# A change to a kernel

A Trainium2 kernel in Tile for eight cores. Each change is traced through the code before it is run; then its result is given, and at the end why.

## The inputs

From the reference program:

~~~python
D_MODEL = 1024
BATCH = 1
SEQ = 2048
DEPTH = 1
HG_HEADS = 8
HG_DK = 128
HG_DV = D_MODEL // HG_HEADS
HG_CHUNK = 64
RET_HEADS = 8
RET_DV = D_MODEL // RET_HEADS
RET_DK = RET_DV // 2
RET_CHUNK = 128
ROPE_BASE = 10000.0
EPS = 1e-6
HG_Q = HG_HEADS * HG_DK
HG_V = HG_HEADS * HG_DV
RET_Q = RET_HEADS * RET_DK
RET_V = RET_HEADS * RET_DV
SPLITS = [HG_Q, HG_Q, HG_V, HG_V, RET_Q, RET_Q, RET_V, RET_V, D_MODEL, D_MODEL]
D_IN = sum(SPLITS)
kernel_name = "hybrid_hgrn2_retention_gated_block"
_drawn_inputs = setup_float32
def setup_float32(seed: int = 0) -> dict:
    key = jax.random.key(0)
    ks = jax.random.split(key, 12)
    f32 = jnp.float32
    x = jax.random.normal(ks[0], (BATCH, SEQ, D_MODEL), f32)
    c = jax.random.normal(ks[1], (BATCH, D_MODEL), f32)
    norm_g = 1.0 + 0.05 * jax.random.normal(ks[2], (DEPTH, D_MODEL), f32)
    w_ada = 0.5 * D_MODEL ** -0.5 * jax.random.normal(ks[3], (DEPTH, D_MODEL, 3 * D_MODEL), f32)
    b_ada = 0.02 * jax.random.normal(ks[4], (DEPTH, 3 * D_MODEL), f32)
    w_in = D_MODEL ** -0.5 * jax.random.normal(ks[5], (DEPTH, D_MODEL, D_IN), f32)
    hg_lb_logits = 0.5 * jax.random.normal(ks[6], (DEPTH + 1, HG_Q), f32)
    hg_norm_g = 1.0 + 0.05 * jax.random.normal(ks[7], (DEPTH, HG_V), f32)
    ret_norm_g = 1.0 + 0.05 * jax.random.normal(ks[8], (DEPTH, RET_V), f32)
    w_out = D_MODEL ** -0.5 * jax.random.normal(ks[9], (DEPTH, D_MODEL, D_MODEL), f32)
    final_g = 1.0 + 0.05 * jax.random.normal(ks[10], (D_MODEL,), f32)
    return {"x": x, "c": c, "norm_g": norm_g, "w_ada": w_ada, "b_ada": b_ada,
            "w_in": w_in, "hg_lb_logits": hg_lb_logits, "hg_norm_g": hg_norm_g,
            "ret_norm_g": ret_norm_g, "w_out": w_out, "final_g": final_g}
def setup_float32(seed=0):
    import zlib
    import numpy as np
    out = dict(_drawn_inputs(seed))
    spreads = {}
    factors = {'norm_g': 4.096, 'b_ada': 3.833, 'hg_lb_logits': 8.0, 'hg_norm_g': 8.0, 'ret_norm_g': 8.0}
    for name, (base, spread) in spreads.items():
        noise = np.random.default_rng([zlib.crc32(name.encode()), seed]).standard_normal(out[name].shape)
        drawn = base * np.exp(spread * noise) if base else spread * noise
        out[name] = __import__('jax').numpy.asarray(drawn.astype(out[name].dtype))
    for name, factor in factors.items():
        out[name] = (out[name] * factor).astype(out[name].dtype)
    return out
def setup_inputs():
    return {k: jnp.asarray(v).astype(jnp.bfloat16) for k, v in setup_float32(0).items()}
~~~

## The kernel

This version passes the check below.

~~~python
import numpy as np
import ml_dtypes
import concourse.bass as bass
from concourse import mybir
BF = mybir.dt.bfloat16
F32 = mybir.dt.float32
U16 = mybir.dt.uint16
A = mybir.AluOpType
AF = mybir.ActivationFunctionType
D, L, P = 1024, 2048, 128
NB, CB = 4, 4
EPS = 1e-6
GROUP = [list(range(8))]
LEVELS = (1, 2, 4, 8, 16, 32, 64)
def input_shard_spec():
    return {"c": (None, ("core_a", "core_b", "hbm")), "w_ada": (None, ("core_a", "core_b", "hbm"), None)}
def _tables():
    pos = np.arange(L, dtype=np.float64)
    inv = 1.0 / (10000.0 ** np.linspace(0.0, 1.0, 32))
    ang = pos[:, None] * inv[None, :]
    cs = np.stack([np.cos(ang), np.sin(ang)])
    cs = cs.reshape(2, 16, P, 32).transpose(2, 0, 1, 3)
    rot = np.zeros((8, P, 2, 16, 2, 32))
    gam = np.zeros((8, P, 1), np.float32)
    i = np.arange(P, dtype=np.float64)
    for h in range(8):
        g = 1.0 - 2.0 ** (-5.0 - h)
        rot[h, :, :, :, 0, :] = cs * (g ** (i + 1))[:, None, None, None]
        rot[h, :, :, :, 1, :] = cs * (g ** -(i + 1) * 64.0 ** -0.5)[:, None, None, None]
        gam[h] = g ** 128
    s = np.arange(P)[:, None]
    masks = np.zeros((P, 7 * 64 + P + P), np.uint16)
    for li, c in enumerate(LEVELS):
        t = np.array([u for u in range(P) if (u // c) % 2 == 1])[None, :]
        masks[:, li * 64:(li + 1) * 64] = (s // (2 * c) == t // (2 * c)) & ((s // c) % 2 == 0)
    masks[:, 448:448 + P] = np.eye(P)
    masks[:, 448 + P:] = s <= np.arange(P)[None, :]
    return (rot.reshape(8, P, 2048).astype(ml_dtypes.bfloat16), gam, masks,
            np.eye(P).astype(ml_dtypes.bfloat16))
def kernel(tc, ins, outs):
    nc = tc.nc
    ET = mybir.EngineType
    with tc.manual_schedule(engines={ET.PE, ET.DVE, ET.Activation, ET.Pool, ET.SP}):
        _kernel(tc, nc, ins, outs[0])
def _kernel(tc, nc, ins, out):
    V, S, G, T = nc.vector, nc.scalar, nc.gpsimd, nc.tensor
    rot_np, gam_np, mask_np, eye_np = _tables()
    rot_d = nc.inline_tensor(rot_np, name="rot_tab")
    gam_d = nc.inline_tensor(gam_np, name="gam_tab")
    mask_d = nc.inline_tensor(mask_np, name="mask_tab")
    eye_d = nc.inline_tensor(eye_np, name="eye_tab")
    with tc.sbuf_pool(name="const", bufs=1) as cp, \
            tc.sbuf_pool(name="work", bufs=2) as wp, \
            tc.psum_pool(name="psum", bufs=2) as pp:
        def ptile(tag, shape=(P, 512), dt=F32, bufs=2):
            return pp.tile(list(shape), dt, tag=tag, name=tag, bufs=bufs)
        def const(name, shape, dt=BF):
            return cp.tile(list(shape), dt, name=name)
        eye = const("eye", [P, P])
        rows = const("rows", [34, P])
        xt = [const(f"xt{j}", [P, D]) for j in range(2)]
        wada = const("wada", [P, 3 * D])
        W = const("W", [P, 8, 1152])
        wout = const("wout", [P, 8, D])
        rot = const("rot", [P, 2, 16, 64])
        gam = const("gam", [P, 1], F32)
        masks = const("masks", [P, 704], U16)
        gnrm = const("gnrm", [P, 2, P])
        fing = const("fing", [P, D])
        mhalf = const("mhalf", [P, 16], F32)
        ones = const("ones", [P, P])
        warm = const("warm", [P, 512])
        mall = const("mall", [P, 8, 16], F32)
        gall = const("gall", [P, 8, 8], F32)
        hTp = [const(f"hTp{j}", [P, 2, 8, 8, 64]) for j in range(2)]
        hT = [hTp[b // 2][:, b % 2] for b in range(NB)]
        mrecv = [const(f"mrecv{j}", [P, 8, P]) for j in range(2)]
        orecv = [const(f"orecv{j}", [P, 8, D]) for j in range(2)]
        csl32 = const("csl32", [P, 3], F32)
        csl = const("csl", [P, 1])
        ccol = const("ccol", [P, 1])
        S.dma_start(out=ccol[:], in_=ins["c"].rearrange("o p -> p o"))
        V.memset(mhalf[:], -0.5)
        S.activation(csl32[:, 2:3], mhalf[:, 0:1], AF.Sigmoid)
        S.dma_start(out=wada[:, 0:2048], in_=ins["w_ada"][0, :, 0:2048])
        pid = nc.sync.partition_id()
        SP = nc.sync
        def load_x(j, h):
            SP.dma_start(out=xt[j][64 * h:64 * h + 64, :],
                         in_=ins["x"][0, bass.ds(pid * 64 + 512 * (2 * j + h), 64), :])
        wi = ins["w_in"][0].rearrange("(k p) n -> p k n", p=P)
        def loadw(dst, src, n):
            SP.dma_start(out=W[:, :, dst:dst + n], in_=wi[:, :, bass.ds(pid * n + src, n)])
        def hold(ap):
            V.memset(ap, 0.0)
        load_x(0, 0)
        load_x(0, 1)
        SP.dma_start(out=eye[:], in_=eye_d[:, :])
        loadw(128, 1024, 128)
        SP.dma_start(out=rows[0:24, :], in_=ins["b_ada"].rearrange("o (k p) -> (o k) p", p=P))
        SP.dma_start(out=rows[24:32, :], in_=ins["norm_g"].rearrange("o (k p) -> (o k) p", p=P))
        SP.dma_start(out=rows[32:34, :], in_=ins["hg_lb_logits"][:, bass.ds(pid * 128, 128)])
        loadw(0, 0, 128)
        loadw(256, 2048, 128)
        SP.dma_start(out=wada[:, 2048:3072], in_=ins["w_ada"][0, :, 2048:3072])
        V.memset(warm[:], 0.0)
        V.memset(ones[:], 1.0)
        def dummy(n):
            pw = ptile("st", bufs=1)
            for _ in range(n):
                T.matmul(pw[:], ones[:], warm[:], start=True, stop=True)
        dummy(8)
        S.activation(csl32[:, 0:1], ccol[:], AF.Sigmoid)
        V.tensor_tensor(csl[:], ccol[:], csl32[:, 0:1], A.mult)
        mpart = const("mpart", [P, 24], F32)
        amod = const("amod", [P, 24], F32)
        gate = const("gate", [P, D])
        snd = [const(f"snd{b}", [P, 8, 64]) for b in range(NB)]
        xsq = const("xsq", [P, D])
        xn = [const(f"xn{j}", [P, D]) for j in range(2)]
        xr = const("xr", [P, 8], F32)
        pt = ptile("tr", (P, 1024), BF, 1)
        cc_box = tc.collective(replica_groups=GROUP, sems=15, stream="all",
                               shared_outs=[mall[:], gall[:]] + hT + [t[:] for t in mrecv] + [t[:] for t in orecv])
        cc = cc_box.__enter__()
        def bcast(i, dst, src, pat, kw="repeat"):
            inc = cc.remote_dma_broadcast_einops(dst, src, remote_sem=cc.sems[i], **{kw: pat})
            cc.wait_inc(cc.sems[i], inc, acquire=[dst])
        RP, HP, AP_ = "R p f -> S p R f", "R p k f -> S p k R f", "R p S f -> S p R f"
        pm = ptile("proj")
        for n in range(16):
            T.matmul(pm[:, n:n + 1], wada[:, 128 * n:128 * n + 128], csl[:], start=True, stop=True)
        V.tensor_copy(mpart[:, 0:16], pm[:, 0:16])
        dummy(9)
        bcast(0, mall[:], mpart[:, 0:16], RP)
        def xnorm(j):
            S.activation(xsq[:, 0:640], xt[j][:, 0:640], AF.Square, accum_out=xr[:, 4 * j:4 * j + 1])
            V.tensor_tensor(xsq[:, 640:1024], xt[j][:, 640:1024], xt[j][:, 640:1024], A.mult)
            V.tensor_reduce(xr[:, 4 * j + 1:4 * j + 2], xsq[:, 640:1024], mybir.AxisListType.X, A.add)
        def xscale(j):
            G.tensor_tensor(xr[:, 4 * j + 2:4 * j + 3], xr[:, 4 * j:4 * j + 1], xr[:, 4 * j + 1:4 * j + 2], A.add)
            G.tensor_scalar(xr[:, 4 * j + 2:4 * j + 3], xr[:, 4 * j + 2:4 * j + 3], 1.0 / D, EPS, A.mult, A.add)
            G.tensor_tensor(xr[:, 4 * j + 3:4 * j + 4], xr[:, 4 * j + 2:4 * j + 3], mhalf[:, 0:1], A.pow)
        def xmul(j):
            for h in range(2):
                V.tensor_scalar(xn[j][:, 512 * h:512 * h + 512], xt[j][:, 512 * h:512 * h + 512], xr[:, 4 * j + 3:4 * j + 4], None, A.mult)
        def xtrans(j):
            res = []
            for g in range(2):
                px = ptile("lev", (P, 512), BF)
                for k in range(4):
                    T.transpose(px[:, 128 * k:128 * k + 128], xn[j][:, 512 * g + 128 * k:512 * g + 128 * k + 128], eye[:])
                res.append(px[:].rearrange("p (k h i) -> p k h i", k=4, h=2))
            return res
        cols = const("cols", [P, 34], F32)
        lb = const("lb", [P, 4], F32)
        xnorm(0)
        xscale(0)
        T.transpose(pt[:, 0:34], rows[:], eye[0:34, 0:34])
        V.tensor_copy(cols[:], pt[:, 0:34])
        xmul(0)
        px0 = xtrans(0)
        V.tensor_copy(snd[0][:, 0:4], px0[0][:, :, 0, :])
        bcast(1, hT[0][:, 0:4], snd[0][:, 0:4], HP)
        S.copy(snd[0][:, 4:8], px0[1][:, :, 0, :])
        bcast(2, hT[0][:, 4:8], snd[0][:, 4:8], HP)
        V.tensor_reduce(amod[:, 0:16], mall[:].rearrange("p r f -> p f r"), mybir.AxisListType.X, A.add)
        V.tensor_tensor(amod[:, 0:16], amod[:, 0:16], cols[:, 0:16], A.add)
        V.scalar_tensor_tensor(amod[:, 8:16], amod[:, 8:16], 1.0, cols[:, 24:32], A.add, A.mult)
        for g in range(2):
            S.copy(snd[1][:, 4 * g:4 * g + 4], px0[g][:, :, 1, :])
        hold(W[0:1, 0, 384:385])
        loadw(384, 4096, 64)
        loadw(448, 4608, 64)
        loadw(512, 5120, 128)
        load_x(1, 0)
        load_x(1, 1)
        SP.dma_start(out=masks[:], in_=mask_d[:, :])
        V.tensor_tensor(lb[:, 0:1], cols[:, 32:33], cols[:, 33:34], A.subtract)
        S.activation(lb[:, 1:2], lb[:, 0:1], AF.Sigmoid)
        S.activation(lb[:, 2:3], lb[:, 0:1], AF.Sigmoid, scale=-1.0)
        G.tensor_scalar(lb[:, 3:4], lb[:, 2:3], -1.0, None, A.mult)
        pmg = ptile("o")
        for n in range(8):
            T.matmul(pmg[:, n:n + 1], wada[:, 2048 + 128 * n:2176 + 128 * n], csl[:], start=True, stop=True)
        dummy(8)
        Asb = [const(f"Asb{i}", [P, CB, P]) for i in range(2)]
        qkr = [const(f"qkr{i}", [P, CB, 192]) for i in range(2)]
        for i in range(2):
            G.memset(Asb[i][:], 0.0)
            G.memset(qkr[i][:], 0.0)
        ofin = [const(f"ofin{j}", [P, D]) for j in range(2)]
        pending = []
        hooks = {}
        def defer(n, fn):
            pending.append([n, fn])
        def tick():
            for it in pending:
                it[0] -= 1
            ready = [it for it in pending if it[0] <= 0]
            pending[:] = [it for it in pending if it[0] > 0]
            for _, fn in ready:
                fn()
        def flush():
            while pending:
                tick()
        st = [dict() for _ in range(NB)]
        def projT(b, col):
            ps = ptile("proj")
            o4 = ps[:].rearrange("p (r i c) -> p c r i", r=2, c=CB)
            for k in range(8):
                T.matmul(o4, W[:, k, col:col + 128],
                         hT[b][:, k].rearrange("p (c r) i -> p c r i", r=2), start=(k == 0), stop=(k == 7))
                if k == 3:
                    tick()
                    yield None
            tick()
            yield ps
        def projN(b, c, lo, hi):
            ps = ptile("proj")
            for k in range(8):
                T.matmul(ps[:, 0:hi - lo], hT[b][:, k].rearrange("p r i -> p (r i)")[:, 128 * c:128 * c + 128],
                         W[:, k, lo:hi], start=(k == 0), stop=(k == 7))
                if k == 3:
                    tick()
                    yield None
            tick()
            yield ps
        def gen_qf(b):
            d = st[b]
            for ps in projT(b, 128):
                if ps is None:
                    yield
            sg = wp.tile([P, 512], F32, name="sg", bufs=1)
            S.activation(sg[:], ps[:], AF.Sigmoid)
            d["f"] = f = wp.tile([P, P, CB], F32, name="f")
            d["kk"] = kk = wp.tile([P, P, CB], BF, name="kk")
            d["Tf"] = Tf = [f[:]]
            d["Tb"] = Tb = []
            G.tensor_scalar(f[:].rearrange("p t c -> p (t c)"), sg[:], lb[:, 2:3], lb[:, 1:2], A.mult, A.add)
            n = P
            for _ in range(7):
                n //= 2
                tf = wp.tile([P, n, CB], F32, name=f"tf{n}", bufs=(2 if n == 1 else 1))
                pr = Tf[-1].rearrange("p (n two) c -> p n two c", two=2)
                G.tensor_tensor(tf[:], pr[:, :, 0, :], pr[:, :, 1, :], A.mult)
                Tf.append(tf[:])
            defer(1, lambda: V.tensor_scalar(kk[:].rearrange("p t c -> p (t c)"), sg[:], lb[:, 3:4], lb[:, 2:3], A.mult, A.add))
            def tbcopy(i):
                def go():
                    tb = wp.tile([P, P >> i, CB], BF, name=f"tb{P >> i}")
                    S.copy(tb[:], Tf[i])
                    Tb.append(tb[:])
                return go
            for i in range(7):
                defer(2 + i, tbcopy(i))
            yield
            for ps in projT(b, 0):
                if ps is None:
                    yield
            sq = wp.tile([P, 512], BF, name="sq", bufs=1)
            S.activation(sq[:], ps[:], AF.Sigmoid)
            d["q"] = q = wp.tile([P, P, CB], BF, name="q")
            defer(1, lambda: V.tensor_tensor(q[:].rearrange("p t c -> p (t c)"), ps[:], sq[:], A.mult))
            yield
        def gen_v(b):
            d = st[b]
            d["vv"] = vv = wp.tile([P, CB, 384], BF, name="vv")
            m1 = wp.tile([P, CB, 2, 2, 32], BF, name="m1", bufs=1)
            m2 = wp.tile([P, CB, 2, 2, 32], BF, name="m2", bufs=1)
            qkr_ = qkr[b % 2]
            qk = vv[:, :, 128:256].rearrange("p c (a h d) -> p c a h d", a=2, h=2)
            rv_ = qkr_[:, :, 0:128].rearrange("p c (a h d) -> p c a h d", a=2, h=2)
            def rotary(c0):
                cc = slice(c0, c0 + 2)
                for hh in range(2):
                    cs = [rot[:, w, CB * b + c0:CB * b + c0 + 2, :].rearrange("p c (a d) -> p c a d", a=2) for w in range(2)]
                    G.tensor_tensor(m1[:, cc, :, hh, :], qk[:, cc, :, hh, :], cs[0], A.mult)
                    G.tensor_tensor(m2[:, cc, :, hh, :], qk[:, cc, :, hh, :], cs[1], A.mult)
                G.tensor_tensor(rv_[:, cc, :, 0, :], m1[:, cc, :, 0, :], m2[:, cc, :, 1, :], A.subtract)
                G.tensor_tensor(rv_[:, cc, :, 1, :], m1[:, cc, :, 1, :], m2[:, cc, :, 0, :], A.add)
            for c in range(CB):
                for ps in projN(b, c, 256, 640):
                    if ps is None:
                        yield
                S.copy(vv[:, c, :], ps[:, 0:384])
                if c % 2:
                    rotary(c - 1)
                yield
        def gen_g(b):
            d = st[b]
            sz = wp.tile([P, CB, 512], BF, name="sz", bufs=1)
            zz = wp.tile([P, CB, 256], BF, name="zz", bufs=1)
            d["gg"] = gg = wp.tile([P, CB, 256], BF, name="gg")
            def mult_z(c, ps):
                return lambda: V.tensor_tensor(zz[:, c, :], ps[:, 0:256], sz[:, c, 0:256], A.mult)
            def mult_g(c):
                cc = slice(c - 1, c + 1)
                return lambda: V.tensor_tensor(gg[:, cc], zz[:, cc], sz[:, cc, 256:512], A.mult)
            for c in range(CB):
                for ps in projN(b, c, 640, 1152):
                    if ps is None:
                        yield
                S.activation(sz[:, c, :], ps[:], AF.Sigmoid)
                defer(1, mult_z(c, ps))
                if c % 2:
                    cc = slice(c - 1, c + 1)
                    G.tensor_tensor(sz[:, cc, 256:512], sz[:, cc, 256:512],
                                    gnrm[:].rearrange("p a e -> p (a e)").unsqueeze(1).to_broadcast([P, 2, 256]), A.mult)
                    defer(3, mult_g(c))
                yield
        def gen_att(b):
            d = st[b]
            q, kk, Tf, Tb, vv = d["q"], d["kk"], d["Tf"], d["Tb"], d["vv"]
            qf = q[:].rearrange("p t c -> p (t c)")
            Ab = Asb[b % 2]
            qkr_ = qkr[b % 2]
            qkT = wp.tile([P, CB, 2, P], BF, name="qkT", bufs=1)
            sc = wp.tile([P, CB, P], BF, name="sc", bufs=1)
            kt = wp.tile([P, CB, P], BF, name="kt", bufs=1)
            def ret_t():
                pq = ptile("tr", (P, 1024), BF, 1)
                for c in range(CB):
                    T.transpose(pq[:, 256 * c:256 * c + 128], qkr_[:, c, 0:128], eye[:])
                    T.transpose(pq[:, 256 * c + 128:256 * c + 256], qkr_[:, c, 64:192], eye[:])
                S.copy(qkT[:].rearrange("p c a t -> p (c a t)"), pq[:])
            def ret_s():
                pscr = ptile("lev")
                for c in range(CB):
                    T.matmul(pscr[:, 128 * c:128 * c + 128], qkT[:, c, 1, :], qkT[:, c, 0, :], start=True, stop=True)
                V.tensor_tensor(sc[:], pscr[:].rearrange("p (c t) -> p c t", c=CB),
                                masks[:, 576:704].unsqueeze(1).to_broadcast([P, CB, P]), A.mult)
            def ret_u():
                pst = ptile("st", bufs=1)
                for c in range(CB):
                    T.matmul(pst[:, 128 * c:128 * c + 128], qkr_[:, c, 64:192], vv[:, c, 256:384], start=True, stop=True)
                d["R"] = Rn = wp.tile([P, CB, P], F32, name="Rn")
                d["Rb"] = Rb = wp.tile([P, CB, P], BF, name="Rb")
                for c in range(CB):
                    prev = Rn[:, c - 1] if c else (st[b - 1]["R"][:, CB - 1] if b else None)
                    if prev is None:
                        V.tensor_copy(Rn[:, 0], pst[:, 0:128])
                    else:
                        V.scalar_tensor_tensor(Rn[:, c], prev, gam[:, 0:1], pst[:, 128 * c:128 * c + 128], A.mult, A.add)
                S.activation(Rb[:], Rn[:], AF.Copy, scale=gam[:, 0:1])
            def intra(lhs, vo):
                po = ptile("o")
                for c in range(CB):
                    T.matmul(po[:, 128 * c:128 * c + 128], lhs(c), vv[:, c, vo:vo + 128], start=(c == 0), stop=False,
                             skip_group_check=True)
                return po
            def inter(po, lhs, key):
                for c in range(CB):
                    if b or c:
                        T.matmul(po[:, 128 * c:128 * c + 128], lhs(c), d[key][:, c - 1] if c else st[b - 1][key][:, CB - 1],
                                 start=False, stop=(c == CB - 1), skip_group_check=True)
            def norms(a, po, step=CB):
                for c0 in range(0, CB, step):
                    cs = slice(c0, c0 + step)
                    for c in range(c0, c0 + step):
                        S.activation(junk[:], po[:, 128 * c:128 * c + 128], AF.Square, accum_out=ss[:, a, c:c + 1])
                    G.tensor_scalar(ss[:, a, cs], ss[:, a, cs], 1.0 / P, EPS, A.mult, A.add)
                    G.tensor_tensor(rs[:, a, cs], ss[:, a, cs], mhalf[:, 0:step], A.pow)
            def gated(a, po):
                for c in range(CB):
                    V.scalar_tensor_tensor(m_[:, a, c, :], po[:, 128 * c:128 * c + 128], rs[:, a, c:c + 1],
                                           d["gg"][:, c, 128 * a:128 * a + 128], A.mult, A.mult)
            ss = wp.tile([P, 2, CB], F32, name="ss")
            rs = wp.tile([P, 2, CB], F32, name="rs")
            junk = wp.tile([P, P], BF, name="junk")
            m_ = wp.tile([P, 2, CB, P], BF, name="m_")
            pd = ptile("lev")
            for c in range(CB):
                T.matmul(pd[:, 128 * c:128 * c + 128], kk[:, :, c], q[:, :, c], start=True, stop=True)
            V.tensor_tensor(qf, qf, Tb[0].rearrange("p t c -> p (t c)"), A.mult)
            V.copy_predicated(Ab[:], masks[:, 448:576].unsqueeze(1).to_broadcast([P, CB, P]),
                              pd[:].rearrange("p (c t) -> p c t", c=CB))
            yield 1
            if b:
                send_m(b - 1)
            for li, c2 in enumerate(LEVELS):
                qv = q[:].rearrange("p (n two w) c -> p n two w c", two=2, w=c2)
                kv = kk[:].rearrange("p (n two w) c -> p n two w c", two=2, w=c2)
                nb = 64 // c2
                pl_ = ptile("lev")
                for c in range(CB):
                    T.matmul(pl_[:, 64 * c:64 * c + 64].rearrange("p (n w) -> p n w", w=c2),
                             kk[:, :, c], qv[:, :, 1, :, c], start=True, stop=True)
                tbv = Tb[li].rearrange("p (n two) c -> p n two c", two=2)
                for dst, src in ((qv[:, :, 1], tbv[:, :, 0, :]), (kv[:, :, 0], tbv[:, :, 1, :])):
                    V.tensor_tensor(dst, dst, src.unsqueeze(2).to_broadcast([P, nb, c2, CB]), A.mult)
                Av = Ab[:].rearrange("p c (n two w) -> p c n two w", two=2, w=c2)
                if c2 == 64 or c2 == 1:
                    ov = Av[:, :, 0, 1, :] if c2 == 64 else Av[:, :, :, 1, 0]
                    V.copy_predicated(ov, masks[:, 64 * li:64 * li + 64].unsqueeze(1).to_broadcast([P, CB, 64]),
                                      pl_[:, 0:256].rearrange("p (c t) -> p c t", c=CB))
                else:
                    V.copy_predicated(
                        Av[:, :, :, 1, :],
                        masks[:, 64 * li:64 * li + 64].rearrange("p (n w) -> p n w", w=c2).unsqueeze(1).to_broadcast([P, CB, nb, c2]),
                        pl_[:, 0:256].rearrange("p (c n w) -> p c n w", c=CB, w=c2))
                yield 1
                if li == 2:
                    ret_t()
                    yield 0.5
                if li == 3:
                    ret_s()
                    yield 0.5
                if li == 4:
                    ret_u()
                    yield 1.5
                if li == 6:
                    poB = intra(lambda c: sc[:, c, :], 256)
                    inter(poB, lambda c: qkT[:, c, 0, :], "Rb")
                    norms(1, poB)
                    yield 0.5
            pk = ptile("tr", (P, 1024), BF, 1)
            for c in range(CB):
                T.transpose(pk[:, 128 * c:128 * c + 128], kk[:, :, c], eye[:])
            S.copy(kt[:].rearrange("p c d -> p (c d)"), pk[:, 0:512])
            yield 1.5
            pst = ptile("st", bufs=1)
            for c in range(CB):
                T.matmul(pst[:, 128 * c:128 * c + 128], kt[:, c, :], vv[:, c, 0:128], start=True, stop=True)
            d["S"] = Sn = wp.tile([P, CB, P], F32, name="Sn")
            d["Sb"] = Sb = wp.tile([P, CB, P], BF, name="Sb")
            for c in range(CB - (b == NB - 1)):
                prev = Sn[:, c - 1] if c else (st[b - 1]["S"][:, CB - 1] if b else None)
                if prev is None:
                    V.tensor_copy(Sn[:, 0], pst[:, 0:128])
                else:
                    V.scalar_tensor_tensor(Sn[:, c], prev, Tf[7][:, 0, c:c + 1], pst[:, 128 * c:128 * c + 128], A.mult, A.add)
            S.copy(Sb[:, 0:CB - 1], Sn[:, 0:CB - 1])
            if b < NB - 1:
                S.copy(Sb[:, CB - 1], Sn[:, CB - 1])
            yield 1
            poA = intra(lambda c: Ab[:, c, :], 0)
            yield 1.5
            inter(poA, lambda c: q[:, :, c], "Sb")
            norms(0, poA, 2)
            if b == NB - 1:
                hooks["norms"]()
            yield 1
            if b == NB - 1:
                flush()
            gated(1, poB)
            yield 1.5
            for h in range(2):
                for c in (2 * h, 2 * h + 1):
                    V.scalar_tensor_tensor(m_[:, 0, c, :], poA[:, 128 * c:128 * c + 128], rs[:, 0, c:c + 1],
                                           d["gg"][:, c, 0:128], A.mult, A.mult)
                V.tensor_tensor(m_[:, 0, 2 * h:2 * h + 2], m_[:, 0, 2 * h:2 * h + 2], m_[:, 1, 2 * h:2 * h + 2], A.add)
            d["m_"] = m_
            if b == NB - 1:
                yield 1.5
                send_m(b)
        def send_m(b):
            m_ = st[b]["m_"]
            pmt = ptile("tr", (P, 1024), BF, 1)
            mT = wp.tile([P, 512], BF, name="mT")
            for c in range(CB):
                T.transpose(pmt[:, 128 * c:128 * c + 128], m_[:, 0, c, :], eye[:])
            S.copy(mT[:], pmt[:, 0:512])
            if b == NB - 1:
                hooks["trans"]()
            mdst = mrecv[b // 2][:, :, 64 * (b % 2):64 * (b % 2) + 64]
            bcast(7 + b, mdst, mT[:].rearrange("p (s f) -> p s f", s=8), AP_, "rearrange")
            if b == NB - 1:
                hooks["sent"]()
        def fin_state(blocks, sem):
            j = blocks[0] // 2
            lo, hi = 64 * (blocks[0] % 2), 64 * (blocks[-1] % 2) + 64
            return dict(j=j, lo=lo, hi=hi, blocks=blocks, sem=sem, of=ofin[j], orv=orecv[j][lo:hi],
                        fs=wp.tile([P, 4], F32, name="fs", bufs=3), py=[None, None])
        def fin_mm(F):
            j, hi = F["j"], F["hi"]
            for hh in range(2):
                F["py"][hh] = py = ptile("proj")
                T.matmul(py[0:hi], eye[:, 0:hi], xt[j][:, 512 * hh:512 * hh + 512], start=True, stop=False)
                for k in range(8):
                    T.matmul(py[0:hi], mrecv[j][:, k, 0:hi], wout[:, k, 512 * hh:512 * hh + 512], start=False, stop=(k == 7))
                    if k == 3:
                        tick()
                        yield None
                tick()
                yield hh
        def fin_sq(F, hh):
            lo, hi = F["lo"], F["hi"]
            junk = wp.tile([P, 512], BF, name="fj", bufs=1)
            S.activation(junk[lo:hi], F["py"][hh][lo:hi], AF.Square, accum_out=F["fs"][lo:hi, hh:hh + 1])
        def fin_rstd(F, E):
            lo, hi, fs = F["lo"], F["hi"], F["fs"]
            E.tensor_tensor(fs[lo:hi, 2:3], fs[lo:hi, 0:1], fs[lo:hi, 1:2], A.add)
            E.tensor_scalar(fs[lo:hi, 2:3], fs[lo:hi, 2:3], 1.0 / D, EPS, A.mult, A.add)
            G.tensor_tensor(fs[lo:hi, 3:4], fs[lo:hi, 2:3], mhalf[lo:hi, 0:1], A.pow)
        def fin_scale(F, hh):
            lo, hi = F["lo"], F["hi"]
            cs = slice(512 * hh, 512 * hh + 512)
            V.scalar_tensor_tensor(F["of"][lo:hi, cs], F["py"][hh][lo:hi], F["fs"][lo:hi, 3:4], fing[lo:hi, cs], A.mult, A.mult)
        def fin_send(F):
            lo, hi, j = F["lo"], F["hi"], F["j"]
            bcast(F["sem"], F["orv"], F["of"][lo:hi], RP)
            for b in F["blocks"]:
                SP.dma_start(out=out[0, 512 * b:512 * b + 512, :].rearrange("(r i) d -> i r d", i=64),
                             in_=orecv[j][64 * (b % 2):64 * (b % 2) + 64, :, :])
        def gen_fin_early(blocks, sem):
            F = fin_state(blocks, sem)
            lo, hi, of = F["lo"], F["hi"], F["of"]
            yb = wp.tile([P, D], F32, name="yb", bufs=1)
            for hh in fin_mm(F):
                if hh is not None:
                    fin_sq(F, hh)
                    S.copy(yb[lo:hi, 512 * hh:512 * hh + 512], F["py"][hh][lo:hi])
                yield
            fin_rstd(F, G)
            def scale(hh):
                cs = slice(512 * hh, 512 * hh + 512)
                return lambda: S.activation(of[lo:hi, cs], yb[lo:hi, cs], AF.Copy, scale=F["fs"][lo:hi, 3:4])
            def finish():
                V.tensor_tensor(of[lo:hi], of[lo:hi], fing[lo:hi], A.mult)
                fin_send(F)
            defer(2, scale(0))
            defer(2, scale(1))
            defer(3, finish)
        def run(*gens):
            for g in gens:
                for _ in g:
                    pass
            flush()
        def chain(*gens):
            for g in gens:
                yield from g
        def merge(a, b, scale=1.0):
            acc = 0.5
            for w in a:
                acc += w * scale
                if acc < 1.0:
                    tick()
                while acc >= 1.0:
                    if next(b, tick) is tick:
                        tick()
                    acc -= 1.0
            for _ in b:
                pass
            flush()
        for k in range(8):
            if k % 3 == 2:
                S.activation(hT[0][:, k], hT[0][:, k], AF.Identity, bias=amod[:, k:k + 1], scale=amod[:, 8 + k:9 + k])
            else:
                V.tensor_scalar(hT[0][:, k], hT[0][:, k], amod[:, 8 + k:9 + k], amod[:, k:k + 1], A.mult, A.add)
        def affine(b):
            for k in range(8):
                V.tensor_scalar(snd[b][:, k, :], snd[b][:, k, :], amod[:, 8 + k:9 + k], amod[:, k:k + 1], A.mult, A.add)
            bcast(b + 2, hT[b], snd[b][:], HP)
        affine(1)
        hold(W[0:1, 0, 640:641])
        SP.dma_start(out=rot[:].rearrange("p a b c -> p (a b c)"), in_=rot_d[bass.ds(pid, 1), :, :].rearrange("o p f -> (o p) f"))
        SP.dma_start(out=gam[:], in_=gam_d[bass.ds(pid, 1), :, :].rearrange("o p f -> (o p) f"))
        loadw(640, 3072, 128)
        loadw(768, 6144, 128)
        loadw(896, 7168, 128)
        loadw(1024, 8192, 128)
        SP.dma_start(out=gnrm[:, 0, :], in_=ins["hg_norm_g"][:, bass.ds(pid * 128, 128)].to_broadcast([P, P]))
        SP.dma_start(out=gnrm[:, 1, :], in_=ins["ret_norm_g"][:, bass.ds(pid * 128, 128)].to_broadcast([P, P]))
        SP.dma_start(out=wout[:], in_=ins["w_out"][0].rearrange("(k p) n -> p k n", p=P))
        SP.dma_start(out=fing[:], in_=ins["final_g"].rearrange("(o n) -> o n", o=1).to_broadcast([P, D]))
        V.tensor_copy(mpart[:, 16:24], pmg[:, 0:8])
        bcast(6, gall[:], mpart[:, 16:24], RP)
        def gen_x1():
            yield
            yield
            yield
            xnorm(1)
            xscale(1)
            yield
            yield
            yield
            V.tensor_reduce(amod[:, 16:24], gall[:].rearrange("p r f -> p f r"), mybir.AxisListType.X, A.add)
            V.tensor_tensor(amod[:, 16:24], amod[:, 16:24], cols[:, 16:24], A.add)
            xmul(1)
            yield
            yield
            px1 = xtrans(1)
            for g in range(2):
                for h in range(2):
                    S.copy(snd[2 + h][:, 4 * g:4 * g + 4], px1[g][:, :, h, :])
            yield
            yield
            affine(2)
            affine(3)
        def gen_gate():
            yield
            dg = xsq[:].rearrange("p (k e) -> p k e", k=8)
            for k in range(8):
                V.tensor_scalar(dg[:, k], eye[:], amod[:, 16 + k:17 + k], None, A.mult)
            yield
            yield
            yield
            for h in range(2):
                pg = ptile("o")
                for k in range(4):
                    T.matmul(pg[:, 128 * k:128 * k + 128], ones[:], dg[:, 4 * h + k], start=True, stop=True)
                S.copy(gate[:, 512 * h:512 * h + 512], pg[:])
        def both(a, b):
            for _ in a:
                next(b, None)
                yield
            for _ in b:
                yield
        run(both(chain(gen_qf(0), gen_v(0)), gen_x1()))
        def gen_wout():
            for k in range(8):
                V.tensor_tensor(wout[:, k, :], wout[:, k, :], gate[:], A.mult)
                yield
                yield
        merge(gen_att(0), both(chain(gen_qf(1), gen_g(0), gen_v(1)), gen_gate()), 1.03)
        merge(gen_att(1), both(chain(gen_qf(2), gen_g(1), gen_v(2)), gen_wout()), 1.03)
        merge(gen_att(2), chain(gen_qf(3), gen_g(2), gen_fin_early([0, 1], 11), gen_v(3)), 1.25)
        F2 = fin_state([2], 12)
        hooks["norms"] = lambda: (dummy(12), fin_sq(F2, 0), fin_sq(F2, 1), fin_rstd(F2, G))
        hooks["trans"] = lambda: (dummy(5), fin_scale(F2, 0), fin_scale(F2, 1))
        hooks["sent"] = lambda: fin_send(F2)
        merge(gen_att(3), chain(gen_g(3), fin_mm(F2)), 0.9)
        F3 = fin_state([3], 13)
        for hh in fin_mm(F3):
            if hh is not None:
                fin_sq(F3, hh)
        fin_rstd(F3, V)
        lo, hi = F3["lo"], F3["hi"]
        for hh in range(2):
            cs = slice(512 * hh, 512 * hh + 512)
            fin_scale(F3, hh)
            bcast(13 + hh, F3["orv"][:, :, cs], F3["of"][lo:hi, cs], RP)
        for hh in range(2):
            cs = slice(512 * hh, 512 * hh + 512)
            SP.dma_start(out=out[0, 1536:2048, cs].rearrange("(r i) d -> i r d", i=64), in_=F3["orv"][:, :, cs])
        cc_box.__exit__(None, None, None)
~~~

## The check

Each version is built for the chip and then run in the instruction-level simulator with its race detector on. The run must end, and the outputs must be finite and agree with the reference within bounds. A version can fail by a data race, a semaphore race, a deadlock, NaN or inf, wrong values, a read of memory that it has not written, or a refusal by the build. The simulator fills memory that was never written with NaN and refuses most reads of bytes that still belong to an earlier tile. Tile gives a tile its slot at its first write; tiles of one tag take their slots in the order in which the code first writes them, while other ready work may be reordered; a deadlock over slots is found when the kernel is built.

## Change 1, to the kernel above

~~~diff
--- before.py
+++ after.py
@@ -57,7 +57,7 @@
         def const(name, shape, dt=BF):
             return cp.tile(list(shape), dt, name=name)
         eye = const("eye", [P, P])
-        rows = const("rows", [34, P])
+        rows = const("rows", [42, P])
         xt = [const(f"xt{j}", [P, D]) for j in range(2)]
         wada = const("wada", [P, 3 * D])
         W = const("W", [P, 8, 1152])
@@ -100,6 +100,7 @@
         SP.dma_start(out=rows[0:24, :], in_=ins["b_ada"].rearrange("o (k p) -> (o k) p", p=P))
         SP.dma_start(out=rows[24:32, :], in_=ins["norm_g"].rearrange("o (k p) -> (o k) p", p=P))
         SP.dma_start(out=rows[32:34, :], in_=ins["hg_lb_logits"][:, bass.ds(pid * 128, 128)])
+        SP.dma_start(out=rows[34:42, :], in_=ins["final_g"].rearrange("(k p) -> k p", p=P))
         loadw(0, 0, 128)
         loadw(256, 2048, 128)
         SP.dma_start(out=wada[:, 2048:3072], in_=ins["w_ada"][0, :, 2048:3072])
@@ -152,12 +153,12 @@
                     T.transpose(px[:, 128 * k:128 * k + 128], xn[j][:, 512 * g + 128 * k:512 * g + 128 * k + 128], eye[:])
                 res.append(px[:].rearrange("p (k h i) -> p k h i", k=4, h=2))
             return res
-        cols = const("cols", [P, 34], F32)
+        cols = const("cols", [P, 42], F32)
         lb = const("lb", [P, 4], F32)
         xnorm(0)
         xscale(0)
-        T.transpose(pt[:, 0:34], rows[:], eye[0:34, 0:34])
-        V.tensor_copy(cols[:], pt[:, 0:34])
+        T.transpose(pt[:, 0:42], rows[:], eye[0:42, 0:42])
+        V.tensor_copy(cols[:], pt[:, 0:42])
         xmul(0)
         px0 = xtrans(0)
         V.tensor_copy(snd[0][:, 0:4], px0[0][:, :, 0, :])
@@ -185,10 +186,9 @@
             T.matmul(pmg[:, n:n + 1], wada[:, 2048 + 128 * n:2176 + 128 * n], csl[:], start=True, stop=True)
         dummy(8)
         Asb = [const(f"Asb{i}", [P, CB, P]) for i in range(2)]
-        qkr = [const(f"qkr{i}", [P, CB, 192]) for i in range(2)]
+        qkr = [const(f"qkr{i}", [P, 2, 2, 2, 64]) for i in range(2)]
         for i in range(2):
             G.memset(Asb[i][:], 0.0)
-            G.memset(qkr[i][:], 0.0)
         ofin = [const(f"ofin{j}", [P, D]) for j in range(2)]
         pending = []
         hooks = {}
@@ -270,15 +270,15 @@
             m2 = wp.tile([P, CB, 2, 2, 32], BF, name="m2", bufs=1)
             qkr_ = qkr[b % 2]
             qk = vv[:, :, 128:256].rearrange("p c (a h d) -> p c a h d", a=2, h=2)
-            rv_ = qkr_[:, :, 0:128].rearrange("p c (a h d) -> p c a h d", a=2, h=2)
             def rotary(c0):
                 cc = slice(c0, c0 + 2)
                 for hh in range(2):
                     cs = [rot[:, w, CB * b + c0:CB * b + c0 + 2, :].rearrange("p c (a d) -> p c a d", a=2) for w in range(2)]
                     G.tensor_tensor(m1[:, cc, :, hh, :], qk[:, cc, :, hh, :], cs[0], A.mult)
                     G.tensor_tensor(m2[:, cc, :, hh, :], qk[:, cc, :, hh, :], cs[1], A.mult)
-                G.tensor_tensor(rv_[:, cc, :, 0, :], m1[:, cc, :, 0, :], m2[:, cc, :, 1, :], A.subtract)
-                G.tensor_tensor(rv_[:, cc, :, 1, :], m1[:, cc, :, 1, :], m2[:, cc, :, 0, :], A.add)
+                rv_ = qkr_[:, c0 // 2].rearrange("p a c (h d) -> p c a h d", h=2)
+                G.tensor_tensor(rv_[:, :, :, 0, :], m1[:, cc, :, 0, :], m2[:, cc, :, 1, :], A.subtract)
+                G.tensor_tensor(rv_[:, :, :, 1, :], m1[:, cc, :, 1, :], m2[:, cc, :, 0, :], A.add)
             for c in range(CB):
                 for ps in projN(b, c, 256, 640):
                     if ps is None:
@@ -315,25 +315,29 @@
             qf = q[:].rearrange("p t c -> p (t c)")
             Ab = Asb[b % 2]
             qkr_ = qkr[b % 2]
-            qkT = wp.tile([P, CB, 2, P], BF, name="qkT", bufs=1)
+            qkT = wp.tile([P, 2, 2, P], BF, name="qkT", bufs=1)
             sc = wp.tile([P, CB, P], BF, name="sc", bufs=1)
             kt = wp.tile([P, CB, P], BF, name="kt", bufs=1)
+            kd = wp.tile([P, 2, 2, 2, 64], BF, name="kd", bufs=1)
             def ret_t():
                 pq = ptile("tr", (P, 1024), BF, 1)
-                for c in range(CB):
-                    T.transpose(pq[:, 256 * c:256 * c + 128], qkr_[:, c, 0:128], eye[:])
-                    T.transpose(pq[:, 256 * c + 128:256 * c + 256], qkr_[:, c, 64:192], eye[:])
-                S.copy(qkT[:].rearrange("p c a t -> p (c a t)"), pq[:])
+                for g in range(4):
+                    T.transpose(pq[:, 128 * g:128 * g + 128], qkr_[:, g // 2, g % 2].rearrange("p c d -> p (c d)"), eye[:])
+                S.copy(qkT[:].rearrange("p c a t -> p (c a t)"), pq[:, 0:512])
+                for g in range(2):
+                    S.copy(kd[:, g], qkr_[:, g, 1].unsqueeze(2).to_broadcast([P, 2, 2, 64]))
+            def rT(c, a):
+                return qkT[64 * (c % 2):64 * (c % 2) + 64, c // 2, a, :]
             def ret_s():
                 pscr = ptile("lev")
                 for c in range(CB):
-                    T.matmul(pscr[:, 128 * c:128 * c + 128], qkT[:, c, 1, :], qkT[:, c, 0, :], start=True, stop=True)
+                    T.matmul(pscr[:, 128 * c:128 * c + 128], rT(c, 1), rT(c, 0), start=True, stop=True)
                 V.tensor_tensor(sc[:], pscr[:].rearrange("p (c t) -> p c t", c=CB),
                                 masks[:, 576:704].unsqueeze(1).to_broadcast([P, CB, P]), A.mult)
             def ret_u():
                 pst = ptile("st", bufs=1)
                 for c in range(CB):
-                    T.matmul(pst[:, 128 * c:128 * c + 128], qkr_[:, c, 64:192], vv[:, c, 256:384], start=True, stop=True)
+                    T.matmul(pst[:, 128 * c:128 * c + 128], kd[:, c // 2, c % 2].rearrange("p r d -> p (r d)"), vv[:, c, 256:384], start=True, stop=True)
                 d["R"] = Rn = wp.tile([P, CB, P], F32, name="Rn")
                 d["Rb"] = Rb = wp.tile([P, CB, P], BF, name="Rb")
                 for c in range(CB):
@@ -349,10 +353,10 @@
                     T.matmul(po[:, 128 * c:128 * c + 128], lhs(c), vv[:, c, vo:vo + 128], start=(c == 0), stop=False,
                              skip_group_check=True)
                 return po
-            def inter(po, lhs, key):
+            def inter(po, lhs, key, part=lambda ap, c: ap):
                 for c in range(CB):
                     if b or c:
-                        T.matmul(po[:, 128 * c:128 * c + 128], lhs(c), d[key][:, c - 1] if c else st[b - 1][key][:, CB - 1],
+                        T.matmul(po[:, 128 * c:128 * c + 128], lhs(c), part(d[key][:, c - 1] if c else st[b - 1][key][:, CB - 1], c),
                                  start=False, stop=(c == CB - 1), skip_group_check=True)
             def norms(a, po, step=CB):
                 for c0 in range(0, CB, step):
@@ -411,7 +415,7 @@
                     yield 1.5
                 if li == 6:
                     poB = intra(lambda c: sc[:, c, :], 256)
-                    inter(poB, lambda c: qkT[:, c, 0, :], "Rb")
+                    inter(poB, lambda c: rT(c, 0), "Rb", lambda ap, c: ap[64 * (c % 2):64 * (c % 2) + 64])
                     norms(1, poB)
                     yield 0.5
             pk = ptile("tr", (P, 1024), BF, 1)
@@ -493,16 +497,62 @@
             E.tensor_tensor(fs[lo:hi, 2:3], fs[lo:hi, 0:1], fs[lo:hi, 1:2], A.add)
             E.tensor_scalar(fs[lo:hi, 2:3], fs[lo:hi, 2:3], 1.0 / D, EPS, A.mult, A.add)
             G.tensor_tensor(fs[lo:hi, 3:4], fs[lo:hi, 2:3], mhalf[lo:hi, 0:1], A.pow)
-        def fin_scale(F, hh):
-            lo, hi = F["lo"], F["hi"]
-            cs = slice(512 * hh, 512 * hh + 512)
-            V.scalar_tensor_tensor(F["of"][lo:hi, cs], F["py"][hh][lo:hi], F["fs"][lo:hi, 3:4], fing[lo:hi, cs], A.mult, A.mult)
         def fin_send(F):
             lo, hi, j = F["lo"], F["hi"], F["j"]
             bcast(F["sem"], F["orv"], F["of"][lo:hi], RP)
             for b in F["blocks"]:
                 SP.dma_start(out=out[0, 512 * b:512 * b + 512, :].rearrange("(r i) d -> i r d", i=64),
                              in_=orecv[j][64 * (b % 2):64 * (b % 2) + 64, :, :])
+        class FinT:
+            def __init__(self, b):
+                self.b, self.lo = b, 64 * (b % 2)
+                self.of, self.orv = ofin[1 - b % 2][0:64], orecv[1 - b % 2][0:64]
+                self.fs = wp.tile([P, 2], F32, name="fsT")
+            def resid(self):
+                lo = self.lo
+                self.py = ptile("proj")
+                for n in range(8):
+                    T.matmul(self.py[:, 64 * n:64 * n + 64], xt[1][lo:lo + 64, 128 * n:128 * n + 128], eye[lo:lo + 64, lo:lo + 64],
+                             start=(n == 0), stop=False, skip_group_check=True)
+            def mm(self, n):
+                for k in range(8):
+                    T.matmul(self.py[:, 64 * n:64 * n + 64], wout[:, k, 128 * n:128 * n + 128],
+                             mrecv[1][:, k, self.lo:self.lo + 64], start=False, stop=(k == 7), skip_group_check=True)
+            def evict(self):
+                self.sq = wp.tile([P, 8, 64], BF, name="sqT", bufs=1)
+                self.yg = wp.tile([P, 8, 64], BF, name="ygT", bufs=1)
+                S.activation(self.sq[:].rearrange("p n t -> p (n t)"), self.py[:], AF.Square)
+                V.tensor_tensor(self.yg[:], self.py[:].rearrange("p (n t) -> p n t", n=8),
+                                cols[:, 34:42].unsqueeze(2).to_broadcast([P, 8, 64]), A.mult)
+            def rstd(self):
+                ps = ptile("st", bufs=1)
+                for n in range(8):
+                    T.matmul(ps[0:64, 0:1], self.sq[:, n, :], ones[:, 0:1], start=(n == 0), stop=(n == 7))
+                V.tensor_scalar(self.fs[0:64, 0:1], ps[0:64, 0:1], 1.0 / D, EPS, A.mult, A.add)
+                G.tensor_tensor(self.fs[0:64, 1:2], self.fs[0:64, 0:1], mhalf[0:64, 0:1], A.pow)
+            def trans(self):
+                self.pt = ptile("tr", (P, 1024), BF, 1)
+                for n in range(8):
+                    T.transpose(self.pt[0:64, 128 * n:128 * n + 128], self.yg[:, n, :], eye[:])
+            def scale(self):
+                V.tensor_scalar(self.of[:, 0:512], self.pt[0:64, 0:512], self.fs[0:64, 1:2], None, A.mult)
+                S.activation(self.of[:, 512:1024], self.pt[0:64, 512:1024], AF.Copy, scale=self.fs[0:64, 1:2])
+            def send(self, sem, lo=0, hi=D):
+                bcast(sem, self.orv[:, :, lo:hi], self.of[:, lo:hi], RP)
+            def store(self, lo=0, hi=D):
+                SP.dma_start(out=out[0, 512 * self.b:512 * self.b + 512, lo:hi].rearrange("(r i) d -> i r d", i=64),
+                             in_=self.orv[:, :, lo:hi])
+        def gen_finT(F):
+            F.resid()
+            for n in range(8):
+                F.mm(n)
+                if n % 2:
+                    tick()
+                    yield
+            F.evict()
+            defer(2, F.rstd)
+            defer(2, F.trans)
+            defer(3, lambda: (F.scale(), F.send(12), F.store()))
         def gen_fin_early(blocks, sem):
             F = fin_state(blocks, sem)
             lo, hi, of = F["lo"], F["hi"], F["of"]
@@ -616,22 +666,20 @@
         merge(gen_att(0), both(chain(gen_qf(1), gen_g(0), gen_v(1)), gen_gate()), 1.03)
         merge(gen_att(1), both(chain(gen_qf(2), gen_g(1), gen_v(2)), gen_wout()), 1.03)
         merge(gen_att(2), chain(gen_qf(3), gen_g(2), gen_fin_early([0, 1], 11), gen_v(3)), 1.25)
-        F2 = fin_state([2], 12)
-        hooks["norms"] = lambda: (dummy(12), fin_sq(F2, 0), fin_sq(F2, 1), fin_rstd(F2, G))
-        hooks["trans"] = lambda: (dummy(5), fin_scale(F2, 0), fin_scale(F2, 1))
-        hooks["sent"] = lambda: fin_send(F2)
-        merge(gen_att(3), chain(gen_g(3), fin_mm(F2)), 0.9)
-        F3 = fin_state([3], 13)
-        for hh in fin_mm(F3):
-            if hh is not None:
-                fin_sq(F3, hh)
-        fin_rstd(F3, V)
-        lo, hi = F3["lo"], F3["hi"]
+        F2, F3 = FinT(2), FinT(3)
+        hooks["norms"] = lambda: dummy(12)
+        hooks["trans"] = lambda: dummy(5)
+        hooks["sent"] = lambda: None
+        merge(gen_att(3), chain(gen_g(3), gen_finT(F2)), 0.9)
+        F3.resid()
+        for n in range(8):
+            F3.mm(n)
+        F3.evict()
+        F3.rstd()
+        F3.trans()
+        F3.scale()
         for hh in range(2):
-            cs = slice(512 * hh, 512 * hh + 512)
-            fin_scale(F3, hh)
-            bcast(13 + hh, F3["orv"][:, :, cs], F3["of"][lo:hi, cs], RP)
+            F3.send(13 + hh, 512 * hh, 512 * hh + 512)
         for hh in range(2):
-            cs = slice(512 * hh, 512 * hh + 512)
-            SP.dma_start(out=out[0, 1536:2048, cs].rearrange("(r i) d -> i r d", i=64), in_=F3["orv"][:, :, cs])
+            F3.store(512 * hh, 512 * hh + 512)
         cc_box.__exit__(None, None, None)
~~~

### Trace

1. Hunks in order.
   - `rows` grows to 42 partitions, with a new SP load of `final_g` into `rows[34:42]`.
   - `cols` becomes [P, 42], and the transpose and copy widen to 42.
   - `qkr` becomes [P, 2, 2, 2, 64] and its memset goes.
   - `rotary` writes through a new view.
   - `qkT` is halved, `kd` is new, `rT` selects 64 partitions, and `ret_t`, `ret_s` and `ret_u` are rewritten (tags `tr`, `lev`, `st`).
   - `inter` gains `part`, and `poB` uses it.
   - `fin_scale` gives way to `FinT` and `gen_finT` (tags `proj`, `st`, `tr`; `ofin`, `orecv`, sems 12 to 14).
   - The tail uses `F2` and `F3`, and the hooks shrink.

2. Columns. `final_g` viewed as "(k p) -> k p" is [8, 128] and fills rows 34 to 41. The transpose has K=42 and output [128, 42], with `eye[0:42, 0:42]` as identity. `cols[:, 34:42]` then holds g[128n+p] at column n, which `evict` needs. The writer precedes the reader under the same name. Closed.

3. Is any byte of `qkr` left unwritten now that the memset is gone? `rotary(0)` and `rotary(2)` write pairs 0 and 1; the view "p a c (h d) -> p c a h d" covers both c, both a, and h=0 and h=1. All 512 elements are written. `ret_t` transposes `qkr_[:, g // 2, g % 2]`, with partition index 64*(c%2)+d, into `pq[:, 0:512]`. `rT(c, a)` takes the matching half, so q and k share a start partition. The padding is unnecessary and the product is unchanged.

4. State. `kd[:, g]` has shape [P, 2, 2, 64]; its source is [P, 2, 64] with a repeated axis. `ret_u` therefore puts the 64 state rows on partitions 0–63 and again on 64–127. `part` picks the half that matches `rT(c, 0)`. For b=0, c=0 the matmul is skipped; for c=1 both operands use partitions 64:128. The values agree.

5. Does the halved contraction change how TensorE uses the array? In `ret_s`, c=0 reads partitions 0–63 and c=1 reads partitions 64–127, then 0–63, then 64–127. All four write `pscr`, one [P, 512] fp32 tile, which is 2 KiB, one bank, on all four quadrants. The Trainium skill on PSUM says different row tiles cannot access one bank at the same time, that software must synchronise them, and that two such writes into one bank and quadrant raise a collision. No instruction stands between these four matmuls. Both pass through the PE queue with nothing but queue order, and the Trainium skill on TensorE says matmuls on differing row groups run concurrently, with starts about 4 ns apart. The old code read all 128 partitions for every c, so there was a single row tile. This one does not close: c=0 and c=1 overlap in the bank on the first call, block 0.

6. The same pattern in `inter` for `poB`. c=1 (rows 64–127), c=2 (rows 0–63) and c=3 (rows 64–127) accumulate into the one `o` bank, again back to back. For b=1 there are four such matmuls. It is a second site of the same fault.

7. `FinT.resid`: for b=3, all eight matmuls use rows 64–127, so there is one row tile among them. `start=(n == 0)` clears the bank's bits, and n=1..7 overwrite where bits are clear; `mm` then accumulates with K=128. Output [d, t] equals xt[t, d] plus the projection. Values close.

8. `evict`, `rstd`, `trans`, `scale`. The sum over d of squares via `sq` and `ones` gives 64 rows at `ps[0:64, 0:1]`. `yg` transposed gives [64, 128] per n, in 1024 bf16 columns, one 2 KiB bank. GpSimd touches only `fs` and `mhalf` in SBUF. Legal.

9. Does the single `tr` slot deadlock, with `trans` filling it one tick before `scale` reads it? In `merge` at 0.9, the attention weights through the `poA` intra yield sum to 15.0, so acc has received 0.5+13.5=14.0. `gen_g(3)` uses calls 1–8 and `gen_finT` calls 9–12. Call 13 runs `evict` and, the generator having ended, ticks once. Call 14 runs `rstd` and `trans`, either at that yield or, by rounding, at the following one. In the first case the next yield has acc 0.9 and ticks, so `scale` runs; in the second the `flush()` at b=3 runs it. The next `tr` tile is `pmt` in `send_m(3)`, later in both cases, while `pk` comes earlier. Closed.

10. Receive buffers. `F2` has b=2, so it takes `orecv[1][0:64]`, unused before. `F3` has b=3, so `1 - b % 2` is 0 and it takes `ofin[0][0:64]` and `orecv[0][0:64]`. The early finish for blocks 0 and 1 already had every core broadcast into `orecv[0][0:128]` on sem 11, followed by SP stores reading `orecv[0][0:64]` for block 0. Is a peer's second write held until this core's store has read? Locally the tile tracker sees the store as an earlier reader. The printed lines show no message from a core saying its store is done: `bcast(10, ...)` is sent from `mT`, and depends on nothing in the store. Sems 13 and 14 only count arrivals. In the old kernel each `orecv` region was received once. Whether `remote_dma_broadcast_einops` adds a ready exchange for a reused destination is not in the printed lines, so this is possible only; the store is also issued a whole block earlier, so an actual overlap in time is unlikely even though nothing printed orders it.

11. `F3.send` in halves uses sems 13 and 14, one increment stream each, within `sems=15`; sem 12 serves `F2` once. No semaphore is shared. The removed hooks carried no waits except those Tile derives.

12. Weighing. Values, slots and shapes hold. Two unordered accesses remain. The row-tile writes into one `lev` bank in `ret_s` are met first, in block 0, on every schedule. The reuse of `orecv[0]` by peers comes at the tail. Both are the same class: accesses that nothing orders, a PSUM bank conflict first. The forecast is a reported race; the remaining doubt is whether the simulator models overlapping row tiles and whether the broadcast carries its own handshake.

Verdict before the run: it fails with a data race (chance of passing: 29 in 100).

### Result

The version failed with a data race.

~~~text
concourse.bass_interp.WorkerRaceCondition: Worker process crashed during simulation: 1 (exit code 1), 2 (exit code 1), 3 (exit code 1), 4 (exit code 1), 5 (exit code 1), 6 (exit code 1), 8 (exit code 1)
Worker 1 raised bass_rust.PsumBankConflict: PSUM bank conflict (core 0): PE WRITE(lev_599) and the earlier PE WRITE(lev_599) both use PSUM bank 5, partitions 0-31, and nothing orders them: the earlier instruction is PE instruction #342 and engine PE is only synchronized with PE instructions through #300. PSUM collision: two Tensor Engine matmuls from different row tiles (stationary operands at SBUF partitions 0 and 64, tiling mode 64x128) write the same PSUM bank quadrant (partitions 0-127 and 0-127) without ordering. The PE array runs different row tiles of one tiling mode concurrently; on tr [cut]
Prior Instruction I-600 :  PE Matmult wait:S[DVE_88]>=76 out=[dt.float32@lev_599_set:[[512, 128], [1, 128]]] in=[dt.bfloat16@qkT_463_set:[[512, 64], [1, 128]], dt.bfloat16@qkT_463_set+128:[[512, 64], [1, 128]]] start_tensor_calc=True stop_tensor_calc=True tile_size=(64, 128) tile_position=(0, 0) ldweights=False  layer=timed_kernel
Current Instruction I-601 :  PE Matmult out=[dt.float32@lev_599_set+128:[[512, 128], [1, 128]]] in=[dt.bfloat16@qkT_463_set+32768:[[512, 64], [1, 128]], dt.bfloat16@qkT_463_set+32896:[[512, 64], [1, 128]]] start_tensor_calc=True stop_tensor_calc=True tile_size=(64, 128) tile_position=(64, 0) ldweights=False  layer=timed_kernel
Prior Instruction Traceback:
File "kernel.py", line 44, in kernel
_kernel(tc, nc, ins, outs[0])
File "kernel.py", line 666, in _kernel
merge(gen_att(0), both(chain(gen_qf(1), gen_g(0), gen_v(1)), gen_gate()), 1.03)
File "kernel.py", line 585, in merge
for w in a:
~~~

## Trying a fix

Steps 5 and 6: I-600 and I-601 are `ret_s` c=0 and c=1, tile positions (0, 0) and (64, 0), both writing `lev_599`. `ret_s` needs one bank per row tile; `inter` needs full-height matmuls, so `Rb` gets a zero half. `resid` becomes full height as a precaution.

~~~diff
--- before.py
+++ after.py
@@ -22,5 +22,5 @@
     cs = cs.reshape(2, 16, P, 32).transpose(2, 0, 1, 3)
     rot = np.zeros((8, P, 2, 16, 2, 32))
-    gam = np.zeros((8, P, 1), np.float32)
+    gam = np.zeros((8, P, 3), np.float32)
     i = np.arange(P, dtype=np.float64)
     for h in range(8):
@@ -28,5 +28,7 @@
         rot[h, :, :, :, 0, :] = cs * (g ** (i + 1))[:, None, None, None]
         rot[h, :, :, :, 1, :] = cs * (g ** -(i + 1) * 64.0 ** -0.5)[:, None, None, None]
-        gam[h] = g ** 128
+        gam[h, :, 0] = g ** 128
+        gam[h, 64:, 1] = g ** 128
+        gam[h, :64, 2] = g ** 128
     s = np.arange(P)[:, None]
     masks = np.zeros((P, 7 * 64 + P + P), np.uint16)
@@ -64,5 +66,5 @@
         wout = const("wout", [P, 8, D])
         rot = const("rot", [P, 2, 16, 64])
-        gam = const("gam", [P, 1], F32)
+        gam = const("gam", [P, 3], F32)
         masks = const("masks", [P, 704], U16)
         gnrm = const("gnrm", [P, 2, P])
@@ -330,9 +332,11 @@
                 return qkT[64 * (c % 2):64 * (c % 2) + 64, c // 2, a, :]
             def ret_s():
-                pscr = ptile("lev")
-                for c in range(CB):
-                    T.matmul(pscr[:, 128 * c:128 * c + 128], rT(c, 1), rT(c, 0), start=True, stop=True)
-                V.tensor_tensor(sc[:], pscr[:].rearrange("p (c t) -> p c t", c=CB),
-                                masks[:, 576:704].unsqueeze(1).to_broadcast([P, CB, P]), A.mult)
+                scv = sc[:].rearrange("p (g r) t -> p g r t", r=2)
+                for r in range(2):
+                    pscr = ptile("lev")
+                    for g in range(2):
+                        T.matmul(pscr[:, 128 * g:128 * g + 128], rT(2 * g + r, 1), rT(2 * g + r, 0), start=True, stop=True)
+                    V.tensor_tensor(scv[:, :, r, :], pscr[:, 0:256].rearrange("p (g t) -> p g t", g=2),
+                                    masks[:, 576:704].unsqueeze(1).to_broadcast([P, 2, P]), A.mult)
             def ret_u():
                 pst = ptile("st", bufs=1)
@@ -347,5 +351,7 @@
                     else:
                         V.scalar_tensor_tensor(Rn[:, c], prev, gam[:, 0:1], pst[:, 128 * c:128 * c + 128], A.mult, A.add)
-                S.activation(Rb[:], Rn[:], AF.Copy, scale=gam[:, 0:1])
+                for r in range(2):
+                    S.activation(Rb[:].rearrange("p (g r) t -> p g r t", r=2)[:, :, r, :],
+                                 Rn[:].rearrange("p (g r) t -> p g r t", r=2)[:, :, r, :], AF.Copy, scale=gam[:, 1 + r:2 + r])
             def intra(lhs, vo):
                 po = ptile("o")
@@ -354,8 +360,8 @@
                              skip_group_check=True)
                 return po
-            def inter(po, lhs, key, part=lambda ap, c: ap):
+            def inter(po, lhs, key):
                 for c in range(CB):
                     if b or c:
-                        T.matmul(po[:, 128 * c:128 * c + 128], lhs(c), part(d[key][:, c - 1] if c else st[b - 1][key][:, CB - 1], c),
+                        T.matmul(po[:, 128 * c:128 * c + 128], lhs(c), d[key][:, c - 1] if c else st[b - 1][key][:, CB - 1],
                                  start=False, stop=(c == CB - 1), skip_group_check=True)
             def norms(a, po, step=CB):
@@ -416,5 +422,5 @@
                 if li == 6:
                     poB = intra(lambda c: sc[:, c, :], 256)
-                    inter(poB, lambda c: rT(c, 0), "Rb", lambda ap, c: ap[64 * (c % 2):64 * (c % 2) + 64])
+                    inter(poB, lambda c: qkT[:, c // 2, 0, :], "Rb")
                     norms(1, poB)
                     yield 0.5
@@ -513,5 +519,5 @@
                 self.py = ptile("proj")
                 for n in range(8):
-                    T.matmul(self.py[:, 64 * n:64 * n + 64], xt[1][lo:lo + 64, 128 * n:128 * n + 128], eye[lo:lo + 64, lo:lo + 64],
+                    T.matmul(self.py[:, 64 * n:64 * n + 64], xt[1][:, 128 * n:128 * n + 128], eye[:, lo:lo + 64],
                              start=(n == 0), stop=False, skip_group_check=True)
             def mm(self, n):
~~~

Each `lev` tile in `ret_s` now receives one row tile. `Rb` keeps its upper half for even chunks and its lower half for odd ones, so the full-height product with a packed q pair selects the reader's chunk. PSUM stays at eight banks, and `gam` grows by eight bytes per partition. The main doubt is the reuse of `orecv[0]` in step 10, which the first error hid; passing remains more likely than not. Chance of passing: 66 in 100.

The patched version failed with a data race.

~~~text
concourse.bass_interp.WorkerRaceCondition: Worker process crashed during simulation: 1 (exit code 1), 2 (exit code 1), 3 (exit code 1), 4 (exit code 1), 5 (exit code 1), 6 (exit code 1), 7 (exit code 1), 8 (exit code 1)
Worker 1 raised bass_rust.RaceCondition: Multi-core race on orecv0_126: prior op issued by core 0, current op issued by core 1 (detected on core 0)
WRITE(orecv0_126) without proper synchronization with prior op READ(orecv0_126) that updates DMAHW5_88 to 64, but this WRITE only waited on DMAHW5_88 >= 48. The prior op is SDMA packets on HWDGE queue of SP (qSPDynamicHW) engines 0,1,2,3,4,5,6,7,8,9,10,11,12,13,14,15 (#27 on engine 0).
[cut]
~~~

### A second try, on top of the first

The first try's cause held and its fault is gone; the hidden one of step 10 now shows. The READ of `orecv0_126`, on the SP queue, is likely the block 0 store in `fin_send`: it raises DMAHW5_88 to 64. Core 1's WRITE is likely `F3.send` on sem 13 or 14, which knew only 48. Change 1 set it off with `orecv[1 - b % 2]`, which sends block 3 into `orecv[0][0:64]`. A repair that keeps this reuse must put the store before something every peer awaits. Each peer's `F3.mm` reads `mrecv[1]` after all eight sends on sem 10. A `hold` on one element of that region makes DVE wait for the store; block 3's `m_`, its transposes, `mT` and that send follow. Moving the buffer instead would shift partitions.

~~~diff
--- before.py
+++ after.py
@@ -454,4 +454,5 @@
             if b == NB - 1:
                 flush()
+                hold(orecv[0][0:1, 0, 0:1])
             gated(1, poB)
             yield 1.5
~~~

DVE runs in order, so every block 3 value of `m_` comes after the finished store, and a peer that has counted sem 10 has inherited that order before it writes `orecv[0]`. The element written by the memset follows the same chain. No slot or semaphore is added, and the store never waits for block 3, so no cycle arises. The doubt is whether the detector carries the order across cores through sem 10, or a wrong value in the new finish. Chance of passing: 80 in 100.

The patched version passed the check.

The run confirms that the new finish passes; it was not run on a chip. The two patches together cure both faults; the second makes block 3's later DVE work wait for the block 0 store. Attribution to `fin_send` and `F3.send` was inferred from the code. "Moving the buffer instead would shift partitions" holds only while the transposes, `fs` and `of` stay at partition 0. No run tested the `inter` or `resid` hunk alone. No other reused `orecv` region is printed.

## Why change 1 failed

The first rule comes from the message and the Trainium skill's PSUM page: software must order writes of different row tiles of one tiling mode to one bank and quadrant. The zero padding of `qkr` had protected these lines: the slice `64:192` held 64 columns of k and 64 of zeros, so its transpose had 128 rows.

The second rule: a push into a peer's buffer must be ordered after that peer's last read of it. The push of block 3 was not, so the broadcast brings no handshake that would order it. `wait_inc` makes this core's later accesses to the acquired buffer wait; it holds back no peer's send into it. Before the change each `orecv` region was received once, so no store had to precede a later arrival.

A chip would be harmed by the first fault: the page reports error 1004 for such writes at four or more fp32 columns, and these have 128.

The trace in hindsight. The forecast was right. Step 5 decided it. Step 3's remark that the padding is unnecessary holds for the values only: the padding also kept each contraction at 128 rows, and so in one row tile.

Step 6's second site in `inter` was never reported by a run, since the first try removed it together with the first site. Step 10's reuse of `orecv[0]` was left open there as only possible; the first try's run settled it as a race. That step's remark that an overlap in time is unlikely does not help, because the detector asks for order. The patched version keeps the reuse and supplies the missing order through sem 10. Step 12's doubts are settled too: the checker models overlapping row tiles, and the broadcast carries no handshake that orders this reuse.

To carry over. When a change slices matmul operands at different start partitions, here 0 and 64, check whether consecutive matmuls then write the same PSUM bank and quadrants. Queue order does not separate different row tiles of one tiling mode, even when their output columns are disjoint. When a change reuses a receive buffer, look for a chain of waits that puts this core's last read of the bytes before every sender's next push.
